# Expert phase: share the low-part split of the down weights between the vector engine and GpSimd for tiles of at most 256 rows, and move the release of the output buffer to the start of the next trip

A Trainium2 kernel in raw Bass, reviewed for correctness before it was run.

## The reference

~~~python
import math
import jax, jax.numpy as jnp
from jax import lax
import numpy as np
D_MODEL = 1024
BATCH = 1
SEQ = 2048
DEPTH = 1
HEAD_DIM = 64
ATTN_GROUPS = ((128, 1), (512, 4), (2048, 16))
N_ATTN_GROUPS = len(ATTN_GROUPS)
HEADS_PER_GROUP = 8
N_ATTN_HEADS = N_ATTN_GROUPS * HEADS_PER_GROUP
ATTN_OUT_WIDTH = HEADS_PER_GROUP * HEAD_DIM
QKV_WIDTH = 3 * N_ATTN_HEADS * HEAD_DIM
BLOCK = 128
REL_BUCKETS = 32
REL_MAX_DIST = 2048
SSM_WIDTH = D_MODEL // 2
SSM_GROUP = 16
SSM_GROUPS = SSM_WIDTH // SSM_GROUP
SSM_STATE = 64
IN_WIDTH = QKV_WIDTH + SSM_WIDTH + 2 * D_MODEL
N_EXPERTS = 32
TOP_K = 4
D_FF = D_MODEL
SWIGLU_LIMIT = 7.0
SWIGLU_ALPHA = 1.702
EPS = 1e-6
kernel_name = "hybrid_dilated_attn_s5_moe_block"
def rms_norm(x, g):
    xf = x.astype(jnp.float32)
    y = xf * lax.rsqrt(jnp.mean(xf * xf, axis=-1, keepdims=True) + EPS) * g.astype(jnp.float32)
    return y.astype(x.dtype)
def head_rms_norm(t, g):
    tf = t.astype(jnp.float32)
    return tf * lax.rsqrt(jnp.mean(tf * tf, axis=-1, keepdims=True) + EPS) * g.astype(jnp.float32)[:, None, :]
def rel_bucket_np(dist):
    max_exact = REL_BUCKETS // 2
    d = np.maximum(dist, 1).astype(np.float32)
    large = max_exact + (np.log(d / max_exact) / math.log(REL_MAX_DIST / max_exact)
                         * (REL_BUCKETS - max_exact)).astype(np.int32)
    large = np.minimum(large, REL_BUCKETS - 1)
    return np.where(dist < max_exact, dist, large).astype(np.int32)
def dilated_window_attention(q, k, v, bias_table, window, dilation):
    b, s, h, dh = q.shape
    span = window // dilation
    L = s // dilation
    blk = min(BLOCK, L)
    nblk = -(-L // blk)
    Lp = nblk * blk
    def to_blocks(t):
        t = t.reshape(b, L, dilation, h, dh).transpose(0, 2, 1, 3, 4).reshape(b * dilation, L, h, dh)
        t = jnp.pad(t, ((0, 0), (0, Lp - L), (0, 0), (0, 0)))
        return t.reshape(b * dilation, nblk, blk, h, dh)
    def with_prev(t):
        prev = jnp.pad(t, ((0, 0), (1, 0), (0, 0), (0, 0), (0, 0)))[:, :-1]
        return jnp.concatenate([prev, t], axis=2)
    qb = to_blocks(q)
    kc = with_prev(to_blocks(k))
    vc = with_prev(to_blocks(v))
    qi = np.arange(blk)[:, None]
    ki = np.arange(2 * blk)[None, :]
    steps = qi + blk - ki
    band = (steps >= 0) & (steps <= span)
    key_pos = np.arange(nblk)[:, None] * blk - blk + np.arange(2 * blk)[None, :]
    mask = band[None] & (key_pos >= 0)[:, None, :]
    bucket = rel_bucket_np(np.clip(steps, 0, None) * dilation)
    bias = jnp.transpose(bias_table[bucket], (2, 0, 1)).astype(jnp.float32)
    logits = jnp.einsum('nbqhd,nbkhd->nbhqk', qb, kc) + bias
    logits = jnp.where(mask[None, :, None], logits, -jnp.inf)
    m = jnp.max(logits, axis=-1, keepdims=True)
    p = jnp.exp(logits - m)
    den = jnp.sum(p, axis=-1)
    o = jnp.einsum('nbhqk,nbkhd->nbqhd', p, vc) / jnp.transpose(den, (0, 1, 3, 2))[..., None]
    lse = jnp.transpose(m[..., 0] + jnp.log(den), (0, 1, 3, 2))
    o = o.reshape(b, dilation, Lp, h, dh)[:, :, :L].transpose(0, 2, 1, 3, 4).reshape(b, s, h, dh)
    lse = lse.reshape(b, dilation, Lp, h)[:, :, :L].transpose(0, 2, 1, 3).reshape(b, s, h)
    return o, lse
def s5_ssm(u, a_re, a_im, log_dt, b_re, b_im, c_re, c_im, d_skip):
    bsz, s, _ = u.shape
    uf = u.astype(jnp.float32).reshape(bsz, s, SSM_GROUPS, SSM_GROUP)
    lam = lax.complex(a_re.astype(jnp.float32), a_im.astype(jnp.float32))
    dt = jnp.exp(log_dt.astype(jnp.float32))[:, None]
    a_bar = jnp.exp(lam * dt)
    b_mat = lax.complex(b_re.astype(jnp.float32), b_im.astype(jnp.float32))
    b_bar = ((a_bar - 1.0) / lam)[..., None] * b_mat
    bu = jnp.einsum('bsgc,gnc->bsgn', uf.astype(jnp.complex64), b_bar)
    a_full = jnp.broadcast_to(a_bar, bu.shape)
    def combine(earlier, later):
        a1, b1 = earlier
        a2, b2 = later
        return a2 * a1, a2 * b1 + b2
    _, states = lax.associative_scan(combine, (a_full, bu), axis=1)
    c_mat = lax.complex(c_re.astype(jnp.float32), c_im.astype(jnp.float32))
    y = jnp.einsum('bsgn,gcn->bsgc', states, c_mat).real
    y = y + d_skip.astype(jnp.float32).reshape(SSM_GROUPS, SSM_GROUP) * uf
    return y.reshape(bsz, s, SSM_WIDTH).astype(u.dtype)
def moe_ffn(h, w_router, b_router, w_gu, b_gu, w_down, b_down):
    b, s, d = h.shape
    t = h.reshape(-1, d)
    logits = (t @ w_router + b_router).astype(jnp.float32)
    top_v, top_i = lax.top_k(logits, TOP_K)
    gates = jax.nn.softmax(top_v, axis=-1)
    flat_e = top_i.reshape(-1)
    order = jnp.argsort(flat_e)
    e_sorted = flat_e[order]
    tok = order // TOP_K
    xs = t[tok]
    sizes = jnp.bincount(flat_e, length=N_EXPERTS).astype(jnp.int32)
    gu = lax.ragged_dot(xs, w_gu, sizes) + b_gu[e_sorted]
    x_glu = jnp.minimum(gu[:, :D_FF], SWIGLU_LIMIT)
    x_lin = jnp.clip(gu[:, D_FF:], -SWIGLU_LIMIT, SWIGLU_LIMIT)
    act = x_glu * jax.nn.sigmoid(SWIGLU_ALPHA * x_glu) * (x_lin + 1.0)
    out = lax.ragged_dot(act, w_down, sizes) + b_down[e_sorted]
    out = out * gates.reshape(-1)[order][:, None].astype(out.dtype)
    y = jnp.zeros_like(t).at[tok].add(out)
    return y.reshape(b, s, d)
def setup_inputs(seed: int = 0) -> dict:
    key = jax.random.key(seed)
    ks = jax.random.split(key, 26)
    f32 = jnp.float32
    L = DEPTH
    nrm = lambda k, shape, scale: jax.random.normal(k, shape, f32) * scale
    n_idx = jnp.arange(SSM_STATE, dtype=f32)
    return {
        "x": nrm(ks[0], (BATCH, SEQ, D_MODEL), 1.0),
        "g_mix": 1.0 + nrm(ks[1], (L, D_MODEL), 0.02),
        "w_in": nrm(ks[2], (L, D_MODEL, IN_WIDTH), D_MODEL ** -0.5),
        "q_gain": 1.0 + nrm(ks[3], (L, N_ATTN_GROUPS, HEAD_DIM), 0.02),
        "k_gain": 1.0 + nrm(ks[4], (L, N_ATTN_GROUPS, HEAD_DIM), 0.02),
        "rel_bias": nrm(ks[5], (REL_BUCKETS, N_ATTN_HEADS), 0.5),
        "ssm_a_re": -0.5 + nrm(ks[6], (L, SSM_GROUPS, SSM_STATE), 0.01),
        "ssm_a_im": math.pi * n_idx + nrm(ks[7], (L, SSM_GROUPS, SSM_STATE), 0.01),
        "ssm_log_dt": jax.random.uniform(ks[8], (L, SSM_GROUPS), f32, math.log(1e-3), math.log(1e-1)),
        "ssm_b_re": nrm(ks[9], (L, SSM_GROUPS, SSM_STATE, SSM_GROUP), (2 * SSM_GROUP) ** -0.5),
        "ssm_b_im": nrm(ks[10], (L, SSM_GROUPS, SSM_STATE, SSM_GROUP), (2 * SSM_GROUP) ** -0.5),
        "ssm_c_re": nrm(ks[11], (L, SSM_GROUPS, SSM_GROUP, SSM_STATE), (2 * SSM_STATE) ** -0.5),
        "ssm_c_im": nrm(ks[12], (L, SSM_GROUPS, SSM_GROUP, SSM_STATE), (2 * SSM_STATE) ** -0.5),
        "ssm_d": nrm(ks[13], (L, SSM_WIDTH), 1.0),
        "w_glu": nrm(ks[14], (L, SSM_WIDTH, SSM_WIDTH), SSM_WIDTH ** -0.5),
        "b_glu": nrm(ks[15], (L, SSM_WIDTH), 0.01),
        "w_attn_proj": nrm(ks[16], (L, ATTN_OUT_WIDTH, D_MODEL), ATTN_OUT_WIDTH ** -0.5),
        "w_ssm_proj": nrm(ks[17], (L, SSM_WIDTH, D_MODEL), SSM_WIDTH ** -0.5),
        "w_out": nrm(ks[18], (L, D_MODEL, D_MODEL), D_MODEL ** -0.5),
        "g_ffn": 1.0 + nrm(ks[19], (L, D_MODEL), 0.02),
        "w_router": nrm(ks[20], (L, D_MODEL, N_EXPERTS), D_MODEL ** -0.5),
        "b_router": nrm(ks[21], (L, N_EXPERTS), 0.01),
        "w_gate_up": nrm(ks[22], (L, N_EXPERTS, D_MODEL, 2 * D_FF), D_MODEL ** -0.5),
        "b_gate_up": nrm(ks[23], (L, N_EXPERTS, 2 * D_FF), 0.01),
        "w_down": nrm(ks[24], (L, N_EXPERTS, D_FF, D_MODEL), D_FF ** -0.5),
        "b_down": nrm(ks[25], (L, N_EXPERTS, D_MODEL), 0.01),
    }
def reference(x, g_mix, w_in, q_gain, k_gain, rel_bias, ssm_a_re, ssm_a_im, ssm_log_dt,
              ssm_b_re, ssm_b_im, ssm_c_re, ssm_c_im, ssm_d, w_glu, b_glu, w_attn_proj,
              w_ssm_proj, w_out, g_ffn, w_router, b_router, w_gate_up, b_gate_up, w_down, b_down):
    b, s, _ = x.shape
    for l in range(DEPTH):
        h = rms_norm(x, g_mix[l])
        proj = h @ w_in[l]
        qkv = proj[..., :QKV_WIDTH].reshape(b, s, 3, N_ATTN_GROUPS, HEADS_PER_GROUP, HEAD_DIM)
        u = proj[..., QKV_WIDTH:QKV_WIDTH + SSM_WIDTH]
        gate_a = proj[..., QKV_WIDTH + SSM_WIDTH:QKV_WIDTH + SSM_WIDTH + D_MODEL]
        gate_b = proj[..., QKV_WIDTH + SSM_WIDTH + D_MODEL:]
        q = head_rms_norm(qkv[:, :, 0], q_gain[l]) * (HEAD_DIM ** -0.5)
        k = head_rms_norm(qkv[:, :, 1], k_gain[l])
        v = qkv[:, :, 2].astype(jnp.float32)
        outs, lses = [], []
        for gi, (window, dilation) in enumerate(ATTN_GROUPS):
            table = rel_bias[:, gi * HEADS_PER_GROUP:(gi + 1) * HEADS_PER_GROUP]
            o_g, lse_g = dilated_window_attention(q[:, :, gi], k[:, :, gi], v[:, :, gi], table, window, dilation)
            outs.append(o_g)
            lses.append(lse_g)
        w_den = jax.nn.softmax(jnp.stack(lses, axis=0), axis=0)
        attn = jnp.einsum('gbsh,gbshd->bshd', w_den, jnp.stack(outs, axis=0))
        y_a = attn.reshape(b, s, ATTN_OUT_WIDTH).astype(x.dtype) @ w_attn_proj[l]
        y_s = s5_ssm(u, ssm_a_re[l], ssm_a_im[l], ssm_log_dt[l], ssm_b_re[l], ssm_b_im[l],
                     ssm_c_re[l], ssm_c_im[l], ssm_d[l])
        y_s = jax.nn.gelu(y_s)
        y_s = y_s * jax.nn.sigmoid(y_s @ w_glu[l] + b_glu[l])
        y_b = y_s @ w_ssm_proj[l]
        mixed = jax.nn.sigmoid(gate_a) * y_a + jax.nn.sigmoid(gate_b) * y_b
        x = x + mixed @ w_out[l]
        h2 = rms_norm(x, g_ffn[l])
        x = x + moe_ffn(h2, w_router[l], b_router[l], w_gate_up[l], b_gate_up[l], w_down[l], b_down[l])
    return x
_drawn_inputs = setup_inputs
def setup_inputs(seed=0):
    import zlib
    import numpy as np
    out = dict(_drawn_inputs(seed))
    spreads = {}
    factors = {'g_mix': 2.929,
     'q_gain': 4.985,
     'k_gain': 5.45,
     'ssm_a_re': 200.0,
     'b_glu': 26.072,
     'b_gate_up': 8.0,
     'b_down': 22.792,
     'ssm_a_im': 21.805,
     'ssm_log_dt': 22.867,
     'ssm_b_re': 28.334,
     'ssm_b_im': 31.744,
     'ssm_c_re': 32.056,
     'ssm_c_im': 31.592,
     'b_router': 4.238}
    for name, (base, spread) in spreads.items():
        noise = np.random.default_rng([zlib.crc32(name.encode()), seed]).standard_normal(out[name].shape)
        drawn = base * np.exp(spread * noise) if base else spread * noise
        out[name] = __import__('jax').numpy.asarray(drawn.astype(out[name].dtype))
    for name, factor in factors.items():
        out[name] = (out[name] * factor).astype(out[name].dtype)
    return out
~~~

## The kernel before

This version passed the check below.

Parts that the change does not touch are left out, as marked.

~~~python
from contextlib import ExitStack
import numpy as np
import concourse.bass as bass
from concourse import mybir
ALU = mybir.AluOpType
ACT = mybir.ActivationFunctionType
AX = mybir.AxisListType
F32 = mybir.dt.float32
F32R = mybir.dt.float32r
I32 = mybir.dt.int32
U32 = mybir.dt.uint32
ds = bass.ds
P = 128
D = 1024
KD = D // P
S = 2048
NT = S // P
DH = 64
GROUPS = ((128, 1), (512, 4), (2048, 16))
HG = 8
AW = HG * DH
NFT = AW // P
QKV = 3 * len(GROUPS) * AW
EPS = 1e-6
CH = 512
NCH = S // CH
NBLK = CH // P
MASKED = 1e30
BUCKETS, MAX_DIST = 32, 2048
STEPS_W = 384
RW = DH + 2
SW = 512
SG, SC, SN = 32, 16, 64
PAIRS = SG // 2
TS = 16
NC = S // TS
NE = 32
TOPK = 4
FF = 1024
NF = FF // P
SIZES = (384, 336, 320, 304, 288, 272, 256, 240, 224, 208, 192, 176, 160)
LARGE, HALF = SIZES[0], 256
POOL_SPLIT = 0
NK = len(SIZES)
NGT = LARGE // P
REGION = -(-S // LARGE) * LARGE
SLOTS = NE * REGION + LARGE
DUMP = S + LARGE
TW = 3 + NK
TILES = 2 * NE + 2
LIMIT, ALPHA = 7.0, 1.702
class Tools:
    used = []
    def __init__(self, nc, ctx, tag):
        self.nc, self.ctx, self.tag, self.taken, self.cleared = nc, ctx, tag, [], []
        ctx.callback(self.give_back)
    def sb(self, name, shape, dt=F32):
        return self.ctx.enter_context(self.nc.sbuf_tensor(f"{self.tag}_{name}", list(shape), dt))
    def ps(self, name, shape=(P, 512), dt=F32):
        return self.ctx.enter_context(self.nc.psum_tensor(f"{self.tag}_{name}", list(shape), dt))
    def sem(self, name):
        self.taken.append(self.nc.alloc_semaphore(f"{self.tag}_{name}"))
        return self.taken[-1]
    def give_back(self):
        for sem in self.cleared:
            self.nc.release_semaphore(sem)
        Tools.used = Tools.used + self.taken
    def clear_used(self, pool):
        for sem in Tools.used:
            pool.sem_clear(sem)
        self.cleared, Tools.used = Tools.used, []
    def sems(self, names):
        return [self.sem(n) for n in names.split()]
class Steps:
    def __init__(self, eng, sem, base=0):
        self.eng, self.sem, self.base, self.n = eng, sem, base, 0
    def __call__(self, ins):
        self.n += 1
        ins.then_inc(self.sem, 1)
        self.eng.wait_ge(self.sem, self.base + self.n)
def stop_until(eng, sem, value, tick):
    eng.wait_ge(sem, value)
    eng.sem_inc(tick, 1)
def on_rows(row, n):
    return row.rearrange("(a w) -> a w", a=1).to_broadcast([n, row.shape[0]])
# ... lines 86 to 101 left out
def project(nc, x, g_row, w_in, ident, ssm, rel_bias, onehot, prm, rho, s5_d, rows_d, rep_d, u_d, qkv_d, gate_d,
            pads, fills):
    XR, RAW, RING, OR, OB = 3, 4, 9, 3, 6
    MAPS, TABLES, BIAS = 3, 6, 9
    HALVINGS = 10
    TWO_PI = 2 * np.pi
# ... lines 108 to 110 left out
    ROUND = 1.5 * 2.0 ** 23
    BP = 4
    NG = len(GROUPS)
    CONST, CONST_AT = 10, (3, 6, 9, 12)
    W, OM, KT = TS * SC, (TS + 1) * SC, TS * SC // P
    a_re, a_im, log_dt, b_re, b_im, c_re, c_im, d_skip = ssm
    tab_d, cpad_d, inT_d, first_d = s5_d
    U, V, Q, GATE = "u", "v", "q", "gate"
# ... lines 119 to 122 left out
    NM = len(mats)
    NS = NM * KD
    with ExitStack() as ctx:
# ... lines 126 to 193 left out
        with nc.Block() as block:
# ... lines 195 to 492 left out
            def _(dve):
# ... lines 494 to 511 left out
                def low(b):
                    for h in range(2):
                        part = (slice(None), slice(4 * h, 4 * h + 4), slice(b * P, (b + 1) * P))
                        dve.wait_ge(hh_ready, 2 * b + h + 1)
                        tt(hl[part], pt[h][:, :].rearrange("p (k n) -> p k n", k=4), hh[part].bitcast(F32),
                           ALU.subtract).then_inc(hl_ready, 1)
                def split(s):
                    dve.wait_ge(wh_ready, s + 1)
                    tt(wl[:, s % RING, :], landed(s)[0][:, :], wh[:, s % RING, :].bitcast(F32), ALU.subtract).then_inc(
                        wl_ready, 1)
                def leave(n):
# ... lines 523 to 705 left out
def s5(nc, u_d, ident, rho, s5_d, y_out, loads):
    tab_d, cpad_d, inT_d, first_d = s5_d
    BP = 4
    NB = PAIRS // BP
    W = TS * SC
    KT = W // P
    JT = TS // KT
    with ExitStack() as ctx:
# ... lines 714 to 739 left out
        with nc.Block() as block:
            @block.sync
            def _(sp):
# ... lines 743 to 767 left out
                def store(b):
                    sp.wait_ge(o_saved, 4 * (b + 1))
                    sp.dma_start(y_out[:, b, :], yT[b % 2][:, :]).then_inc(y_stored[b % 2], 16)
                load_tok(0)
                load_maps(0)
# ... lines 773 to 985 left out
def attention(nc, qkv_d, gains, rep_d, ident, pieces, spare, early, rows0, y_src, att_d):
    NB, PR = 6, 3
    AO = 4
# ... lines 989 to 991 left out
    NBL = len(blocks)
    PB = HG // 2
    NU = NBL * PB
    with ExitStack() as ctx:
# ... lines 996 to 1023 left out
        with nc.Block() as block:
# ... lines 1025 to 1057 left out
            def _(pool):
# ... lines 1059 to 1061 left out
                for n in range(NBL):
# ... lines 1063 to 1067 left out
                    if n % 2 and n // 2 < len(pieces):
# ... lines 1069 to 1072 left out
                        pool.wait_ge(high, r + 1)
                        pool.tensor_tensor(l, raw[r % PR][:, :], h.bitcast(F32), ALU.subtract).then_inc(low, 1)
            @block.tensor
            def _(pe):
# ... lines 1077 to 1209 left out
def mix(nc, ident, yT_d, att_d, gate_d, weights, b_glu, w_out, spare, early, rows0, x_rows, mixed_d):
    KA = AW // P
    NO = D // P
    NG = len(GROUPS)
    COMBINE_AT, TURN_AT, SPLIT_AT = ((2, 3, 4, 5), (0, 1, 3, 4)), ((3, 4, 5, 6), (1, 3, 4, 5)), (1, 0)
    GLU_AT = {2: (0, 1), 4: (2, 3)}
    GATED_AT, LOAD_AT = (3, 5), ((2, 3, 4, 5), (1, 2, 4, 5))
    GR, MR, OB = 3, 3, 4
    with ExitStack() as ctx:
# ... lines 1219 to 1245 left out
        with nc.Block() as block:
# ... lines 1247 to 1429 left out
            def _(dve):
                tt = dve.tensor_tensor
                def split_y(c):
                    for k in range(KA):
                        dve.wait_ge(yh_ready, KA * c + k + 1)
                        tt(yl[c % 2][:, k, :], y[:, k, :], yh[c % 2][:, k, :].bitcast(F32), ALU.subtract).then_inc(yl_ready, 1)
                def gate(c, f):
                    dve.wait_ge(sig, KA * c + f + 1)
                    tt(y[:, f, :], y[:, f, :], sg[f % 2][:, :], ALU.mult).then_inc(gated, 1)
                def split_gated(c):
                    for k in range(KA):
                        dve.wait_ge(y2h_ready, KA * c + k + 1)
                        tt(yl[c % 2][:, k, :], y[:, k, :], yh[c % 2][:, k, :].bitcast(F32), ALU.subtract).then_inc(
                            y2l_ready, 1)
                chain = Steps(dve, step)
# ... lines 1445 to 1475 left out
                def save(n):
                    part_ = (slice(None), slice(None), slice(n % NBLK * P, (n % NBLK + 1) * P))
                    z = n // NBLK % 2
                    dve.wait_ge(ah_ready, n + 1)
                    tt(al[z][part_], pt[n % 2][:, :, :], ah[z][part_].bitcast(F32), ALU.subtract).then_inc(al_ready, 1)
                def weighed(t):
                    r = t % GR
# ... lines 1483 to 1539 left out
def route(nc, x, mixed_d, w, early, g_row, w_router, b_router, ident, upper, ones, acc_d, h2_d, slots_d,
          table_d):
    with ExitStack() as ctx:
# ... lines 1543 to 1583 left out
        with nc.Block() as block:
# ... lines 1585 to 1600 left out
            def _(act):
# ... lines 1602 to 1622 left out
                def split(t, i, z, first=False):
# ... lines 1624 to 1627 left out
                    act.activation(mh[z][:, :], mt[z][:, :], ACT.Copy).then_inc(mh_ready, 1)
                def tile(i, z, more):
                    t = 2 * i + z
                    normalise(t + 1, 1 - z)
# ... lines 1632 to 1739 left out
            def _(dve):
# ... lines 1741 to 1745 left out
                FRONT, PER = 2, 13
# ... lines 1747 to 1763 left out
                def split(t, z):
                    dve.wait_ge(mh_ready, t + 1)
                    tt(ml[z][:, :], mt[z][:, :], mh[z][:, :].bitcast(F32), ALU.subtract).then_inc(ml_ready, 1)
                def choose(t, z, chain, more=False):
                    dve.wait_ge(lg_mm, t + 2)
# ... lines 1769 to 1793 left out
                    if more:
                        split(t + 3, 1 - z)
                def tile(i, z, more):
                    t = 2 * i + z
                    chain = Steps(dve, step, FRONT + PER * t)
# ... lines 1799 to 1801 left out
                for k in range(KD):
                    dve.wait_ge(wh_ready, k + 1)
                    tt(wl[:, k, :], w[:, k, :], wh[:, k, :], ALU.subtract).then_inc(wl_ready, 1)
                    if k in (0, KD - 1):
                        split(k // (KD - 1), k // (KD - 1))
# ... lines 1807 to 1828 left out
                chain(tsc(two[:, :], rest[:, :], float(LARGE), None, ALU.is_gt))
                chain(stt(over[:, :], rest[:, :], -float(HALF), two[:, :], ALU.add, ALU.mult))
                chain(tt(rest[:, :], rest[:, :], over[:, :], ALU.subtract))
                tt(above[:, :, :], by_class(rest), limits, ALU.is_gt)
                chain(tt(before[:, :, :], by_class(over), limits, ALU.is_gt))
                chain(tt(above[:, :, :], above[:, :, :], before[:, :, :], ALU.add))
                tt(both[:, 0, :], above[:, 0, :], full[:, :], ALU.add)
                chain(tt(both[:, 1:, :], above[:, 1:, :], above[:, 0:NK - 1, :], ALU.subtract))
                chain(dve.tensor_tensor_scan(flat(upto), junk[:, 0:NK * NE], flat(both), 0.0, ALU.mult, ALU.add))
                tt(end[:, :], upto[:, :, NE - 1], ecol[:, 0:NK], ALU.subtract)
                chain(tsc(flat(before), flat(upto), row[:, :], None, ALU.is_le))
                chain(dve.tensor_reduce(ei[:, :], flat(before), AX.X, ALU.add))
                chain(tt(flat(before), flat(before), flat(upto), ALU.mult))
                chain(dve.tensor_reduce(nth[:, :], flat(before), AX.X, ALU.max))
                tt(nth[:, :], row[:, :], nth[:, :], ALU.subtract)
                chain(tsc(above[:, 0, 0:NK - 1], ecol[:, 1:NK], float(NE), ei[:, :], ALU.mult, ALU.is_le))
                chain(dve.tensor_reduce(kind[:, :], above[:, 0, 0:NK - 1], AX.X, ALU.add))
                tsc(later[:, :], kind[:, :], 1.0, None, ALU.is_ge)
                tsc(whole[:, :], kind[:, :], float(SIZES.index(HALF)), None, ALU.is_equal)
                chain(stt(own[:, :], kind[:, :], -float(NE), ei[:, :], ALU.mult, ALU.add))
                tsc(full[:, :], full[:, :], later[:, :], float(LARGE), ALU.mult, ALU.mult)
# ... lines 1850 to 1852 left out
                chain(tt(pair[:, :], pair[:, :], whole[:, :], ALU.mult))
                chain(stt(at[:, :], nth[:, :], 1.0, pair[:, :], ALU.subtract, ALU.mult))
                tsc(tab_i[:, TW - 1:TW].bitcast(F32), at[:, :], float(LARGE - HALF), float(LARGE), ALU.mult, ALU.add)
                chain(tt(whole[:, :], later[:, :], whole[:, :], ALU.subtract))
                tsc(two[:, :], two[:, :], whole[:, :], float(HALF), ALU.mult, ALU.mult)
                chain(tsc(later[:, :], later[:, :], float(HALF - LARGE), float(LARGE), ALU.mult, ALU.add))
                chain(tt(full[:, :], full[:, :], two[:, :], ALU.add))
                tt(nth[:, :], nth[:, :], later[:, :], ALU.mult)
# ... lines 1861 to 1869 left out
def experts(nc, ident, w_gu, b_gu, w_down, b_down, h2_d, acc_d, slots_d, table_d):
    RAW = 4
    G3 = LARGE // P
    B6 = 2 * G3
    with ExitStack() as ctx:
        t_ = Tools(nc, ctx, "ex")
        tab = t_.sb("tab", [1, TILES * TW], I32)
        wg = [t_.sb(f"wg{r}", [P, KD, 2, P]) for r in range(RAW)]
        wd = [t_.sb(f"wd{r}", [P, D]) for r in range(RAW)]
        wgh, wgl = ([t_.sb(f"{n}{z}", [P, KD, 2, P], F32R) for z in range(2)] for n in ("wgh", "wgl"))
        wdh, wdl = ([t_.sb(f"{n}{z}", [P, D], F32R) for z in range(2)] for n in ("wdh", "wdl"))
        nxt, cur = (t_.sb(n, [P, G3, 2], I32) for n in ("nxt", "cur"))
        lim = t_.sb("lim", [P, 1], I32)
        pos, inside = (t_.sb(n, [P, G3]) for n in ("pos", "inside"))
        xg = t_.sb("xg", [P, G3, D])
        xs = t_.sb("x", [P, 2, KD, LARGE], F32R)
        xh, xl = xs[:, 0, :, :], xs[:, 1, :, :]
# ... lines 1887 to 1889 left out
        ath, atl = ([t_.sb(f"{n}{z}", [P, LARGE], F32R) for z in range(2)] for n in ("ath", "atl"))
        part = [t_.sb(f"part{j}", [P, HALF]) for j in range(2)]
        y = t_.sb("y", [P, G3, D])
        down = [t_.ps(f"d{n}") for n in range(B6)]
        gu = [t_.ps(f"g{j}") for j in range(2)]
        wg_in = [t_.sem(f"wg_in{r}") for r in range(RAW)]
        wd_in = [t_.sem(f"wd_in{r}") for r in range(RAW)]
        (tab_in, sl0_in, b_in, bd_in, wgh_ready, wgl_ready, wdh_ready, wdl_ready, gu_mm, down_mm, gu_read, act_ready, clip, sig,
         part_ready, summed, lower, prod, at_step, turned, xh_ready, xl_ready, sl_in, g_in, cur_ready, b_ready, y_ready, y_scaled, y_out,
         y_free, pos_ready, lim_in, inside_ready) = t_.sems(
            "tab_in sl0_in b_in bd_in wgh_ready wgl_ready wdh_ready wdl_ready gu_mm down_mm gu_read act_ready clip sig "
            "part_ready summed lower prod at_step turned xh_ready xl_ready sl_in g_in cur_ready b_ready y_ready y_scaled y_out "
            "y_free pos_ready lim_in inside_ready")
        tick = t_.sem("tick")
        def numbers(eng):
            eng.wait_ge(tab_in, 16)
# ... lines 1906 to 1912 left out
        def stacked(g, size):
            return size - g * P <= P // 2
        def on_pool(size):
            return size <= POOL_SPLIT
        with nc.Block() as block:
            @block.sync
            def _(sp):
                def expert(i):
                    return sp.value_load(tab[0:1, ds(i * TW, 1)], min_val=0, max_val=NE - 1)
                def weights(e, f):
                    r = f % RAW
                    sp.dma_start(wg[r][:, :, :, :], w_gu[ds(e, 1), f].rearrange("o p k j n -> (o p) k j n")).then_inc(
                        wg_in[r], 16)
                    sp.dma_start(wd[r][:, :], w_down[ds(e, 1), f * P:(f + 1) * P, :].rearrange("o p n -> (o p) n")).then_inc(
                        wd_in[r], 16)
                def biases(e):
                    sp.dma_start(bin_[:, :], b_gu[ds(e, 1)].rearrange("o p n -> (o p) n")).then_inc(b_in, 16)
                sp.dma_start(tab[:, :], table_d.rearrange("a b -> (a b)").rearrange("(o n) -> o n", o=1)).then_inc(tab_in, 16)
                sp.wait_ge(tab_in, 16)
                base = sp.value_load(tab[0:1, 1:2], min_val=0, max_val=NE * REGION)
                sp.dma_start(nxt[:, :, :], slots_d[ds(base, LARGE), :].rearrange("(g p) w -> p g w", p=P)).then_inc(sl0_in, 16)
                e = expert(0)
                weights(e, 0)
                biases(e)
                n = numbers(sp)[-1]
                sp.wait_ge(g_in, 16 * G3)
                for f in range(1, RAW):
                    weights(e, f)
                with sp.Fori(0, n) as i:
                    e = expert(i)
                    for f in range(NF - RAW):
                        sp.wait_ge(wgl_ready, NF * i + f + 1)
                        sp.wait_ge(wdl_ready, NF * i + f + 1)
                        weights(e, f + RAW)
                    sp.wait_ge(y_ready, B6 * i + B6)
                    sp.dma_start(bd[:, :], b_down[ds(e, 1), :].to_broadcast([P, D])).then_inc(bd_in, 16)
                    e = expert(i + 1)
                    sp.wait_ge(b_ready, i + 1)
                    biases(e)
                    for f in range(RAW):
                        sp.wait_ge(wgl_ready, NF * i + NF - RAW + f + 1)
                        sp.wait_ge(wdl_ready, NF * i + NF - RAW + f + 1)
                        weights(e, f)
                for r in range(RAW):
                    sp.wait_ge(wg_in[r], n * (16 * NF // RAW) + 16)
                    sp.wait_ge(wd_in[r], n * (16 * NF // RAW) + 16)
                stop_until(sp, b_in, n * 16 + 16, tick)
            @block.gpsimd
            def _(pool):
                pool.sem_inc(y_free, 1)
                pool.iota(pos[:, :], [[P, G3]], base=0, channel_multiplier=1,
                          allow_small_or_imprecise_dtypes=True).then_inc(pos_ready, 1)
                def limit(i):
                    pool.dma_start(lim[:, :], table_d[ds(i, 1), TW - 1:TW].to_broadcast([P, 1])).then_inc(lim_in, 16)
                def fetch(i, ng, first=False):
                    if first:
                        pool.wait_ge(sl0_in, 16)
                    else:
                        base = pool.value_load(tab[0:1, ds(i * TW + 1, 1)], min_val=0, max_val=NE * REGION)
                        pool.dma_start(nxt[:, :, :], slots_d[ds(base, LARGE), :].rearrange("(g p) w -> p g w", p=P)).then_inc(
                            sl_in, 16)
                        limit(i)
                        stop_until(pool, sl_in, 16 * i, tick)
                        stop_until(pool, turned, B6 * i, tick)
                    for g in range(ng):
                        pool.indirect_dma_start(
                            out=xg[:, g, :], out_offset=None, in_=h2_d,
                            in_offset=bass.IndirectOffsetOnAxis(ap=nxt[:, g, 0:1].bitcast(U32), axis=0)).then_inc(
                                g_in, 16 if g < ng - 1 else 16 * (1 + G3 - ng))
                def tile(i, ng):
                    stop_until(pool, g_in, 16 * G3 * i + 16 * G3, tick)
                    stop_until(pool, lim_in, 16 * i + 16, tick)
                    pool.tensor_copy(cur[:, :, 0], nxt[:, :, 0])
                    pool.tensor_scalar(inside[:, :], pos[:, :], lim[:, :].bitcast(F32), None, ALU.is_lt).then_inc(inside_ready, 1)
                    stop_until(pool, inside_ready, i + 1, tick)
                    pool.tensor_tensor(cur[:, :, 1].bitcast(F32), nxt[:, :, 1].bitcast(F32), inside[:, :],
                                       ALU.mult).then_inc(cur_ready, 1)
                    stop_until(pool, cur_ready, i + 1, tick)
                    fetch(i + 1, ng)
                    for g in range(ng):
                        stop_until(pool, y_scaled, G3 * i + g + 1, tick)
                        pool.indirect_dma_start(
                            out=acc_d, out_offset=bass.IndirectOffsetOnAxis(ap=cur[:, g, 0:1].bitcast(U32), axis=0),
                            in_=y[:, g, :], in_offset=None, compute_op=ALU.add).then_inc(
                                y_out, 16 if g < ng - 1 else 16 * (1 + G3 - ng))
                    pool.wait_ge(y_out, 16 * G3 * i + 16 * G3)
                    pool.sem_inc(y_free, 1)
                pool.wait_ge(pos_ready, 1)
                fetch(0, G3, True)
                limit(0)
                ends = numbers(pool)
                t_.clear_used(pool)
                for k, size in enumerate(SIZES):
                    with pool.Fori(ends[k - 1] if k else 0, ends[k]) as i:
                        tile(i, -(-size // P))
                pool.wait_ge(g_in, ends[-1] * (16 * G3) + 16 * G3)
                pool.wait_ge(lim_in, ends[-1] * 16 + 16)
            @block.tensor
            def _(pe):
                pe.sem_inc(down_mm, 1)
                ends = numbers(pe)
                def turn(i, b, nb):
                    g, h = divmod(b, 2)
                    if b >= 2:
                        pe.wait_ge(xl_ready, B6 * i + b - 1)
                    for k in range(4):
                        last = pe.transpose(gu[b % 2][:, k * P:(k + 1) * P],
                                            xg[:, g, (4 * h + k) * P:(4 * h + k + 1) * P], ident[:, :])
                    last.then_inc(turned, counts_for(b, nb))
                def gate_up(i, f, size):
                    pe.wait_ge(wgl_ready, NF * i + f + 1)
                    if f == 0:
                        pe.wait_ge(xl_ready, B6 * i + B6)
                    h, l = wgh[f % 2], wgl[f % 2]
                    for j in range(2):
                        if f:
                            pe.wait_ge((clip, gu_read)[j], NF * i + f)
                        for k in range(KD):
                            if two_halves(size):
                                pe.matmul(gu[j][:, 0:2 * size].rearrange("p (r n) -> p r n", r=2), h[:, k, j, :],
                                          xs[:, :, k, 0:size], start=(k == 0), stop=False)
                            else:
                                for x in (xh, xl):
                                    pe.matmul(gu[j][:, 0:size], h[:, k, j, :], x[:, k, 0:size],
                                              start=(k == 0 and x is xh), stop=False)
                            last = pe.matmul(gu[j][:, 0:size], l[:, k, j, :], xh[:, k, 0:size], start=False,
                                             stop=(k == KD - 1))
                        last.then_inc(gu_mm, 1)
                def down_product(i, f, g, ng, size):
                    if g == 0:
                        pe.wait_ge(wdl_ready, NF * i + f + 1)
                        pe.wait_ge(act_ready, 2 * NF * i + 2 * f + 2)
                        if f == 0:
                            pe.wait_ge(y_ready, B6 * i + B6)
                    z = f % 2
                    for h in range(2):
                        if stacked(g, size):
                            for m, w in ((P, wdh), (P // 2, wdl)) if f == 0 else ((P // 2, wdl), (P, wdh)):
                                last = pe.matmul(down[2 * g + h][0:m, :], ath[z][:, g * P:g * P + m],
                                                 w[z][:, h * 512:(h + 1) * 512], start=(f == 0 and m == P),
                                                 stop=(f == NF - 1 and m == P))
                            continue
                        for a, w in ((ath, wdh), (ath, wdl), (atl, wdh)):
                            last = pe.matmul(down[2 * g + h][:, :], a[z][:, g * P:(g + 1) * P],
                                             w[z][:, h * 512:(h + 1) * 512], start=(f == 0 and a is ath and w is wdh),
                                             stop=(f == NF - 1 and a is atl))
                    if g == ng - 1:
                        last.then_inc(down_mm, 1)
                def tile(i, size):
                    ng = -(-size // P)
                    gate_up(i, 0, size)
                    for f in range(1, NF):
                        gate_up(i, f, size)
                        for g in range(ng):
                            down_product(i, f - 1, g, ng, size)
                    pe.wait_ge(g_in, 16 * G3 * i + 32 * G3)
                    pe.wait_ge(gu_read, NF * i + NF)
                    for g in range(ng):
                        turn(i + 1, 2 * g, 2 * ng)
                        turn(i + 1, 2 * g + 1, 2 * ng)
                        down_product(i, NF - 1, g, ng, size)
                pe.wait_ge(g_in, 16 * G3)
                for b in range(B6):
                    turn(0, b, B6)
                for k, size in enumerate(SIZES):
                    with pe.Fori(ends[k - 1] if k else 0, ends[k]) as i:
                        tile(i, size)
            @block.scalar
            def _(act):
                ends = numbers(act)
                def split_gate_up(i, f, free=None):
                    if free is not None:
                        act.wait_ge(gu_mm, free)
                    act.wait_ge(wg_in[f % RAW], 16 * (NF // RAW) * i + 16 * (f // RAW) + 16)
                    act.activation(flat(wgh[f % 2][:, :, :, :]), flat(wg[f % RAW][:, :, :, :]), ACT.Copy).then_inc(
                        wgh_ready, 1)
                def split_down(i, f, free=None):
                    if free is not None:
                        act.wait_ge(down_mm, free)
                    act.wait_ge(wd_in[f % RAW], 16 * (NF // RAW) * i + 16 * (f // RAW) + 16)
                    act.activation(wdh[f % 2][:, :], wd[f % RAW][:, :], ACT.Copy).then_inc(wdh_ready, 1)
                def save_x(i, nb):
                    for b in range(nb):
                        g, h = divmod(b, 2)
                        act.wait_ge(turned, B6 * i + b + 1)
                        act.activation(xh[:, 4 * h:4 * h + 4, g * P:(g + 1) * P],
                                       gu[b % 2][:, :].rearrange("p (k n) -> p k n", k=4),
                                       ACT.Copy).then_inc(xh_ready, counts_for(b, nb))
                def scale(i, ng):
                    act.wait_ge(cur_ready, i + 1)
                    for g in range(ng):
                        act.wait_ge(y_ready, B6 * i + B6 + (2 * g + 2 if g < ng - 1 else B6))
                        act.activation(y[:, g, :], y[:, g, :], ACT.Copy, scale=cur[:, g, 1:2].bitcast(F32)).then_inc(
                            y_scaled, 1 if g < ng - 1 else 1 + G3 - ng)
                def tile(i, size):
                    def upper_half(f, j):
                        if two_halves(size):
# ... lines 2110 to 2112 left out
                        else:
                            act.sem_inc(part_ready, 1)
                    act.wait_ge(b_ready, i + 1)
                    for f in range(NF):
# ... lines 2117 to 2124 left out
                        di, nf = divmod(f + 1, NF)
                        split_down(i + di, nf, NF * i + f + 1)
                    scale(i, -(-size // P))
                split_gate_up(0, 0)
                save_x(0, B6)
                split_down(0, 0)
                split_gate_up(0, 1)
                for k, size in enumerate(SIZES):
                    with act.Fori(ends[k - 1] if k else 0, ends[k]) as i:
                        tile(i, size)
            @block.vector
            def _(dve):
                tt, tsc, stt = dve.tensor_tensor, dve.tensor_scalar, dve.scalar_tensor_tensor
                dve.sem_inc(y_ready, B6)
                ends = numbers(dve)
                def split_gate_up(s, z, r):
                    dve.wait_ge(wgh_ready, s + 1)
                    tt(flat(wgl[z][:, :, :, :]), flat(wg[r][:, :, :, :]), flat(wgh[z][:, :, :, :]).bitcast(F32),
                       ALU.subtract).then_inc(wgl_ready, 1)
                def split_down(s, z, r):
                    dve.wait_ge(wdh_ready, s + 1)
                    tt(wdl[z][:, :], wd[r][:, :], wdh[z][:, :].bitcast(F32), ALU.subtract).then_inc(wdl_ready, 1)
                def save_x(i, nb):
                    for b in range(nb):
                        g, h = divmod(b, 2)
                        part = (slice(None), slice(4 * h, 4 * h + 4), slice(g * P, (g + 1) * P))
                        dve.wait_ge(xh_ready, B6 * i + b + 1)
                        tt(xl[part], gu[b % 2][:, :].rearrange("p (k n) -> p k n", k=4), xh[part].bitcast(F32),
                           ALU.subtract).then_inc(xl_ready, counts_for(b, nb))
                def tile(i, size):
                    nb = 2 * -(-size // P)
                    w, tail = slice(0, size), (nb // 2 - 1) * P
                    chain = Steps(dve, at_step, 2 * NF * i)
                    def add_clip(f, j, t, bound, done):
                        bias = bgu[:, NF * j + f:NF * j + f + 1]
                        dve.wait_ge(gu_mm, 2 * NF * i + 2 * f + j + 1)
                        if two_halves(size):
                            dve.wait_ge(part_ready, 2 * NF * i + 2 * f + j + 1)
                            tt(t, gu[j][:, w], part[j][:, w], ALU.add).then_inc(summed, 1)
                            dve.wait_ge(summed, 2 * NF * i + 2 * f + j + 1)
                            tsc(t, t, bound, None, ALU.min).then_inc(done, 1)
                        else:
                            dve.sem_inc(summed, 1)
                            tsc(t, gu[j][:, w], bias, bound, ALU.add, ALU.min).then_inc(done, 1)
                    dve.wait_ge(b_in, 16 * i + 16)
                    dve.tensor_copy(bgu[:, 0:NF], bin_[:, 0:NF])
                    tsc(bgu[:, NF:], bin_[:, NF:], 1.0, None, ALU.add).then_inc(b_ready, 1)
                    dve.wait_ge(b_ready, i + 1)
                    for f in range(NF):
                        z = f % 2
                        add_clip(f, 0, t1[z][:, w], LIMIT, clip)
                        if two_halves(size):
                            dve.wait_ge(sig, NF * i + f + 1)
                            tt(t4[z][:, w], t1[z][:, w], sg[z][:, w], ALU.mult).then_inc(prod, 1)
                        add_clip(f, 1, t2[z][:, w], LIMIT + 1.0, gu_read)
                        if f == 0 and not on_pool(size):
                            split_down(NF * i, 0, 0)
                        if two_halves(size):
                            dve.wait_ge(gu_read, NF * i + f + 1)
                        else:
                            dve.wait_ge(sig, NF * i + f + 1)
                            tt(t4[z][:, w], t1[z][:, w], sg[z][:, w], ALU.mult).then_inc(prod, 1)
                        dve.wait_ge(prod, NF * i + f + 1)
                        chain(stt(at[z][:, w], t2[z][:, w], 1.0 - LIMIT, t4[z][:, w], ALU.max, ALU.mult))
                        if f:
                            dve.wait_ge(down_mm, NF * i + f)
                        chain(dve.tensor_copy(ath[z][:, w], at[z][:, w]))
                        if stacked(nb // 2 - 1, size):
                            for a, b, t, c in ((0, tail, atl, 0), (tail, size, ath, P // 2)):
                                tt(t[z][:, a + c:b + c], at[z][:, a:b], ath[z][:, a:b].bitcast(F32),
                                   ALU.subtract).then_inc(act_ready, 1)
                        else:
                            tt(atl[z][:, w], at[z][:, w], ath[z][:, w].bitcast(F32), ALU.subtract).then_inc(act_ready, 2)
                        if f == NF - 1:
                            save_x(i + 1, nb)
                            add_bias(i, nb, size)
                        split_gate_up(NF * i + f + 2, z, (f + 2) % RAW)
                        if f < NF - 1 and not on_pool(size):
                            split_down(NF * i + f + 1, 1 - z, (f + 1) % RAW)
                def add_bias(i, nb, size):
                    dve.wait_ge(bd_in, 16 * i + 16)
                    dve.wait_ge(y_free, i + 1)
                    dve.wait_ge(down_mm, NF * i + NF + 1)
                    for b in range(nb):
                        g, h = divmod(b, 2)
                        cols = slice(h * 512, (h + 1) * 512)
                        if stacked(g, size):
                            tt(y[0:P // 2, g, cols], down[b][0:P // 2, :], bd[0:P // 2, cols], ALU.add).then_inc(lower, 1)
                        else:
                            tt(y[:, g, cols], down[b][:, :], bd[:, cols], ALU.add).then_inc(y_ready, counts_for(b, nb))
                    if stacked(nb // 2 - 1, size):
                        for b in range(nb - 2, nb):
                            g, h = divmod(b, 2)
                            cols = slice(h * 512, (h + 1) * 512)
                            dve.wait_ge(lower, 2 * i + h + 1)
                            tt(y[0:P // 2, g, cols], down[b][P // 2:P, :], y[0:P // 2, g, cols],
                               ALU.add).then_inc(y_ready, counts_for(b, nb))
                    else:
                        dve.sem_inc(lower, 2)
                split_gate_up(0, 0, 0)
                save_x(0, B6)
                split_gate_up(1, 1, 1)
                for k, size in enumerate(SIZES):
                    with dve.Fori(ends[k - 1] if k else 0, ends[k]) as i:
                        tile(i, size)
def hybrid_layer(nc, a, acc_d):
    Tools.used = []
    scratch = lambda name, shape, dt=F32: nc.dram_tensor(name, list(shape), dt, kind="Internal").ap()
# ... lines 2233 to 2245 left out
    with ExitStack() as outer:
# ... lines 2247 to 2249 left out
        with ExitStack() as over:
# ... lines 2251 to 2266 left out
            with ExitStack() as ctx:
                KA = AW // P
# ... lines 2269 to 2290 left out
def kernel(x, g_mix, w_in, q_gain, k_gain, rel_bias, ssm_a_re, ssm_a_im, ssm_log_dt, ssm_b_re, ssm_b_im, ssm_c_re,
# ... lines 2292 to 2318 left out
    a = {k: nc.dram_tensor(f"in_{k}", v.shape, mybir.dt.from_np(v.dtype), kind="ExternalInput").ap()
         for k, v in arrays.items()}
    out = nc.dram_tensor("out", [DUMP, D], F32, kind="ExternalOutput").ap()
# ... lines 2322 to 2325 left out
~~~

## The change

For tiles of 256 rows or fewer, the vector engine is relieved of most subtractions that form the low half of each down-projection weight block. It keeps block 0 of every tile, and GpSimd takes blocks 1 to 7 through its own `split_down`, counting them on the same `wdl_ready`. So that GpSimd does not sit waiting for a scatter to land, the wait on `y_out` and the increment of `y_free` move from the end of a trip to the start of the next, after the first GpSimd split.

~~~diff
--- before.py
+++ after.py
@@ -39,9 +39,9 @@
 FF = 1024
 NF = FF // P
 SIZES = (384, 336, 320, 304, 288, 272, 256, 240, 224, 208, 192, 176, 160)
 LARGE, HALF = SIZES[0], 256
-POOL_SPLIT = 0
+POOL_SPLIT = HALF
 NK = len(SIZES)
 NGT = LARGE // P
 REGION = -(-S // LARGE) * LARGE
 SLOTS = NE * REGION + LARGE
@@ -1958,9 +1958,8 @@
                     sp.wait_ge(wd_in[r], n * (16 * NF // RAW) + 16)
                 stop_until(sp, b_in, n * 16 + 16, tick)
             @block.gpsimd
             def _(pool):
-                pool.sem_inc(y_free, 1)
                 pool.iota(pos[:, :], [[P, G3]], base=0, channel_multiplier=1,
                           allow_small_or_imprecise_dtypes=True).then_inc(pos_ready, 1)
                 def limit(i):
                     pool.dma_start(lim[:, :], table_d[ds(i, 1), TW - 1:TW].to_broadcast([P, 1])).then_inc(lim_in, 16)
@@ -1978,9 +1977,18 @@
                         pool.indirect_dma_start(
                             out=xg[:, g, :], out_offset=None, in_=h2_d,
                             in_offset=bass.IndirectOffsetOnAxis(ap=nxt[:, g, 0:1].bitcast(U32), axis=0)).then_inc(
                                 g_in, 16 if g < ng - 1 else 16 * (1 + G3 - ng))
-                def tile(i, ng):
+                def split_down(s, z, r):
+                    stop_until(pool, wdh_ready, s + 1, tick)
+                    pool.tensor_tensor(wdl[z][:, :], wd[r][:, :], wdh[z][:, :].bitcast(F32),
+                                       ALU.subtract).then_inc(wdl_ready, 1)
+                def tile(i, size):
+                    ng = -(-size // P)
+                    if on_pool(size):
+                        split_down(NF * i + 1, 1, 1)
+                    pool.wait_ge(y_out, 16 * G3 * i)
+                    pool.sem_inc(y_free, 1)
                     stop_until(pool, g_in, 16 * G3 * i + 16 * G3, tick)
                     stop_until(pool, lim_in, 16 * i + 16, tick)
                     pool.tensor_copy(cur[:, :, 0], nxt[:, :, 0])
                     pool.tensor_scalar(inside[:, :], pos[:, :], lim[:, :].bitcast(F32), None, ALU.is_lt).then_inc(inside_ready, 1)
@@ -1988,24 +1996,26 @@
                     pool.tensor_tensor(cur[:, :, 1].bitcast(F32), nxt[:, :, 1].bitcast(F32), inside[:, :],
                                        ALU.mult).then_inc(cur_ready, 1)
                     stop_until(pool, cur_ready, i + 1, tick)
                     fetch(i + 1, ng)
+                    if on_pool(size):
+                        for f in range(2, NF):
+                            split_down(NF * i + f, f % 2, f % RAW)
                     for g in range(ng):
                         stop_until(pool, y_scaled, G3 * i + g + 1, tick)
                         pool.indirect_dma_start(
                             out=acc_d, out_offset=bass.IndirectOffsetOnAxis(ap=cur[:, g, 0:1].bitcast(U32), axis=0),
                             in_=y[:, g, :], in_offset=None, compute_op=ALU.add).then_inc(
                                 y_out, 16 if g < ng - 1 else 16 * (1 + G3 - ng))
-                    pool.wait_ge(y_out, 16 * G3 * i + 16 * G3)
-                    pool.sem_inc(y_free, 1)
                 pool.wait_ge(pos_ready, 1)
                 fetch(0, G3, True)
                 limit(0)
                 ends = numbers(pool)
                 t_.clear_used(pool)
                 for k, size in enumerate(SIZES):
                     with pool.Fori(ends[k - 1] if k else 0, ends[k]) as i:
-                        tile(i, -(-size // P))
+                        tile(i, size)
+                pool.wait_ge(y_out, ends[-1] * (16 * G3))
                 pool.wait_ge(g_in, ends[-1] * (16 * G3) + 16 * G3)
                 pool.wait_ge(lim_in, ends[-1] * 16 + 16)
             @block.tensor
             def _(pe):
@@ -2176,9 +2186,9 @@
                         if two_halves(size):
                             dve.wait_ge(sig, NF * i + f + 1)
                             tt(t4[z][:, w], t1[z][:, w], sg[z][:, w], ALU.mult).then_inc(prod, 1)
                         add_clip(f, 1, t2[z][:, w], LIMIT + 1.0, gu_read)
-                        if f == 0 and not on_pool(size):
+                        if f == 0:
                             split_down(NF * i, 0, 0)
                         if two_halves(size):
                             dve.wait_ge(gu_read, NF * i + f + 1)
                         else:
~~~

## The check

The check is the build for the chip, then a run in the instruction-level simulator with its race detector on. The run must end, and the outputs must be finite and agree with the reference within bounds. The ways it can end:

A. it passes
B. a data race: two accesses to the same memory (SBUF, PSUM or DRAM) that nothing orders, a PSUM bank conflict among them
C. a semaphore race: a wait that different increments can meet, or an increment or clear that is not ordered with a wait and can change what the wait sees
D. deadlock or hang: instructions wait on each other for ever, whether the build finds the cycle, the simulator stops, or the run times out
E. NaN or inf turns up in an output or on the way
F. wrong values: finite, but they differ from the reference by more than the check allows
G. a read of memory that was never written or still holds another tile's data, or an access out of bounds
H. the build refuses the kernel: no space, an operand or instruction that the hardware rules do not allow, or a check of the builder such as low-precision accumulation
I. the chip stops the program with an error

## The review, before the run

**`y_free`, `y_out`, `y`, `cur`.** At trip i the pool waits `y_out >= 48*i` and then raises `y_free` to i+1. `add_bias(i)` waits `y_free >= i+1`, so `y` is rewritten only after the scatters of tile i-1. Dropping the initial `pool.sem_inc(y_free, 1)` balances. `cur` is rewritten after that same wait. ACT's reads of it precede `y_scaled`, which the pool has waited for. Accumulating scatters of consecutive tiles stay apart, and the last ones are covered by `pool.wait_ge(y_out, ends[-1] * (16 * G3))`. Safe.

**Deadlock.** The pool's block 1 of tile i needs ACT's `wdh` 1, which needs `clip` of tile i. That needs `add_bias(i-1)`, hence `y_free >= i`, given early in pool trip i-1. The gather for i+1 is issued before blocks 2 to 7, so the PE's turn is not starved. Scatter i waits only on work that needs `y_free = i+1`, already given. No cycle.

**Totals on `wdl_ready`.** Small tiles get 1 (DVE) + 7 (pool) = 8. Large tiles get 8 from DVE. Totals match `NF*i + f + 1`.

**Buffers `wdl`, `wdh`.** ACT writes block f of `wdh` after `down_mm >= NF*i + f`, meaning down product f-2 is done. The pool's write of `wdl[f % 2]` follows through `wdh_ready`. Safe.

**Operands.** The fp32r output and bitcast fp32 input on GpSimd repeat a form already used in `attention`. All operands are in SBUF. Safe. The arithmetic is the same subtraction.

**Order of increments on `wdl_ready`.** This semaphore now has two incrementing engines, and waits look at its intermediate values.
- Pool block 7 of tile i before DVE block 0 of tile i+1: ordered. DVE passes `dve.wait_ge(down_mm, NF * i + NF + 1)` in `add_bias` first, and PE's product 7 waited for all eight splits.
- DVE block 0 before pool block 2: ordered. `wdh` 2 needs product 0, which waits on `act_ready`, raised by DVE after its block 0.
- DVE block 0 against pool block 1: nothing found. The pool waits only `wdh_ready >= NF*i + 2`. ACT's `split_down(i, 1, NF*i + 1)` waits for the previous tile's products and for `wd_in[1]`. In its f = 0 step ACT also needs `clip`, which DVE raises before `split_down(NF * i, 0, 0)`, and `gu_mm`, which comes from PE. No visible wait on this path follows DVE's block 0. The hidden ACT lines would have to wait on a later DVE step, and the visible structure gives no reason for one.

So at base `NF*i`, the value `NF*i + 1` can be reached by either increment. Two waits look at exactly that value.
- PE's `down_product(i, 0)` is rescued for data by `act_ready`, which DVE raises later in its own order.
- SP's `sp.wait_ge(wdl_ready, NF * i + f + 1)` at f = 0 has no such backup. If the pool's block 1 counted first, SP would start `weights(e, 4)` into `wd[0]` while DVE still had to read it. The neighbouring `wgl_ready` wait was met long before.

By time the right order is likely. After the second `part_ready`, DVE needs about 0.4 + 0.2 + 1.2 us. ACT needs about 1.9 us if the next gate/up split comes first, then about 1 us for `wdh` 1, and the pool needs over 2 us more. Values should therefore be right in a run, but no semaphore states this order. A detector that asks which increment satisfies a wait should object on the first tile of size 256 or less.

**Least trust:** `split_down(NF*i + 1, 1, 1)` at the top of the pool's tile, sharing `wdl_ready` with DVE's block 0.

A 0.29, B 0.10, C 0.54, D 0.03, E 0.005, F 0.015, G 0.005, H 0.01, I 0.005.

Forecast: C.

## The result

The version failed with a semaphore race.

~~~text
SemaphoreRace: Pool (I-22747) increments semaphore 151:ex_wdl_ready from 113 to 114 and is not ordered after SP (I-37304)'s wait for it >= 113, which can be met by DVE (I-35258) (incremented it to 113) and also by this update: on hardware the wait may pass after either.
~~~

## The repair

A later version passed the same check. Against the failing version:

~~~diff
--- before.py
+++ after.py
@@ -1974,18 +1974,19 @@
                         stop_until(pool, sl_in, 16 * i, tick)
                         stop_until(pool, turned, B6 * i, tick)
                     for g in range(ng):
                         pool.indirect_dma_start(
                             out=xg[:, g, :], out_offset=None, in_=h2_d,
                             in_offset=bass.IndirectOffsetOnAxis(ap=nxt[:, g, 0:1].bitcast(U32), axis=0)).then_inc(
                                 g_in, 16 if g < ng - 1 else 16 * (1 + G3 - ng))
                 def split_down(s, z, r):
                     stop_until(pool, wdh_ready, s + 1, tick)
+                    stop_until(pool, wdl_ready, s, tick)
                     pool.tensor_tensor(wdl[z][:, :], wd[r][:, :], wdh[z][:, :].bitcast(F32),
                                        ALU.subtract).then_inc(wdl_ready, 1)
                 def tile(i, size):
                     ng = -(-size // P)
                     if on_pool(size):
                         split_down(NF * i + 1, 1, 1)
                     pool.wait_ge(y_out, 16 * G3 * i)
                     pool.sem_inc(y_free, 1)
                     stop_until(pool, g_in, 16 * G3 * i + 16 * G3, tick)
~~~

## Why

`wdl_ready` counts finished down-weight splits, 8 per tile (`NF = FF // P` is 8). After 14 tiles it stands at 112. The message's value is 113 = 8·14 + 0 + 1, so it belongs to trip 14 (counted from 0), block 0. Of SP's two waits on this semaphore, only `sp.wait_ge(wdl_ready, NF * i + f + 1)` in its first inner loop gives 113. The second loop asks for 8·i + 5 to 8·i + 8.

The change puts two engines on that count. DVE keeps block 0 in every tile, because `and not on_pool(size)` was dropped from `if f == 0:`. With `POOL_SPLIT = HALF`, GpSimd takes blocks 1 to 7 of tiles of at most 256 rows, beginning with `split_down(NF * i + 1, 1, 1)` at the top of its trip. That call waits only for `wdh_ready >= NF*i + 2`, which is 114 in trip 14. This says ACT has written `wdh` block 1; it does not say DVE has finished the low part of block 0. No wait in the visible code orders DVE's block 0 before the pool's block 1, and the message says that Pool's update was not ordered after SP's wait and could also have met it.

In the run DVE came first and raised the count from 112 to 113, then Pool raised it from 113 to 114. Nothing forced that. Had Pool counted first, its update would have reached 113 and met SP's wait, which is meant to say that block 0 of `wd` has been read. That is the message: the wait "can be met by DVE (I-35258) (incremented it to 113) and also by this update".

SP's neighbouring wait does not help. `wgl_ready >= 113` is met by DVE's gate/up split for block 0 of tile 14, which DVE issues in the previous trip. Once past both waits, SP issues `weights(e, f + RAW)` for block 4, whose ring place is 4 % 4 = 0, the `wd[0]` that DVE's block 0 reads.

The repair adds one line to the pool's `split_down`: `stop_until(pool, wdl_ready, s, tick)`. In trip 14 block 1 has s = 113, so the pool cannot start that subtraction, let alone count it, until DVE has counted block 0. Its update can then only make 114. This cures the fault: a real order now stands between DVE's read of `wd[0]` and any value of 113. In blocks 2 to 7 the value s is reached by the pool's own previous increment, so the line adds little order there. Whether the checker needs it in those calls is not shown.

The wait adds no cycle that the visible code shows: DVE reaches its block 0 of trip i after `add_bias(i - 1)`, which needs `y_free >= i`, raised in pool trip i-1. The later version passed.

The repair as shown leaves the rest of the change alone. The new place of `pool.wait_ge(y_out, 16 * G3 * i)` and `pool.sem_inc(y_free, 1)`, and the final wait on `y_out`, have nothing to do with the fault.

Two things stay open. The message does not say whether trip 14 was the first tile of 256 rows or fewer. ACT's per-block steps are partly left out, so how wide the window is cannot be worked out from the code.

## On a chip

It could do harm: if GpSimd's block 1 were counted before DVE's block 0, SP could load block 4 into `wd[0]` while DVE still reads it, and the low part for block 0 could be formed from the wrong weights. This rests on the code, and on the Trainium skill's page "Trainium Architecture — The Big Picture", which says the engines run in parallel and synchronise only through semaphores. Whether the timing on a chip ever gives that order is not run.

## The review in hindsight

The forecast was right and named the pair. The deciding step was to list, for each neighbouring pair of increments on the shared semaphore, which wait orders them. Two pairs were closed by `down_mm` and `act_ready`; for "DVE block 0 against pool block 1: nothing found" no wait could be named. The review then looked for waits on exactly `NF*i + 1`. It set PE's aside because `act_ready` backs it, and left SP's, which is the wait in the tool's message.

Its guess that DVE would usually be first agrees with the run, where DVE made 113 and Pool 114. Its remark that the detector would object on the first tile of 256 rows or fewer is not confirmed: the message's count gives trip 14, and it does not tell whether trips of 256 rows or fewer came before it.

## What to carry to other kernels

When part of a job moves from one engine to another but keeps the old counting semaphore, list every pair of neighbouring increments that now come from different engines, and find the wait that orders each pair. Matching totals prove nothing about waits that look at values in between. If nothing orders a pair, one repair is to let the later engine wait for the earlier one's count before the instruction that makes its own increment, as the repaired `split_down` does; then check that the new wait closes no cycle and that no other increment can meet it.
